# A change to a kernel

A Trainium2 kernel in raw Bass. Each change is traced through the code before it is run; then its result is given, and at the end why.

## The inputs

From the reference program:

~~~python
D_MODEL = 1024
BATCH = 1
SEQ = 256
DEPTH = 2
N_MIXERS = 4
GRID_W = 64
CONV_K = 5
NORM_EPS = 1e-6
GDN_HEADS = 8
GDN_DK = 128
GDN_DV = 128
GDN_CHUNK = 64
GDN_QK = GDN_HEADS * GDN_DK
GDN_V = GDN_HEADS * GDN_DV
GDN_CONV_CH = 2 * GDN_QK + GDN_V
GDN_IN = GDN_CONV_CH + GDN_V + 4 * GDN_HEADS
SSD_INNER = 2 * D_MODEL
SSD_HEADDIM = 64
SSD_HEADS = SSD_INNER // SSD_HEADDIM
SSD_GROUPS = 4
SSD_STATE = 128
SSD_CHUNK = 64
SSD_BC = SSD_GROUPS * SSD_STATE
SSD_CONV_CH = SSD_INNER + 2 * SSD_BC
SSD_IN = SSD_INNER + SSD_CONV_CH + 2 * SSD_HEADS
SWA_HEADS = 16
SWA_KV_HEADS = 4
SWA_HEADDIM = 64
SWA_WINDOW = 128
SWA_IN = (SWA_HEADS + 2 * SWA_KV_HEADS) * SWA_HEADDIM
SWA_OUT = SWA_HEADS * SWA_HEADDIM
ROPE_THETA = 10000.0
NA_HEADS = 16
NA_HEADDIM = 64
NA_ROWS = 8
NA_COLS = 16
NA_WIDTH = NA_HEADS * NA_HEADDIM
NA_IN = 3 * NA_WIDTH
PEER_HEADS = 8
PEER_NKEYS = 128
PEER_EXPERTS = PEER_NKEYS * PEER_NKEYS
PEER_QDIM = 256
PEER_HALF = PEER_QDIM // 2
PEER_TOPK = 16
~~~

The reference program's inputs, by name, type and shape:

~~~text
x: float32 [1, 256, 1024]
norm_mix: float32 [2, 1024]
norm_ffn: float32 [2, 1024]
norm_final: float32 [1024]
gdn_w_in: float32 [1, 1024, 4128]
gdn_conv: float32 [1, 5, 3072]
gdn_a_log: float32 [1, 2, 8]
gdn_dt_bias: float32 [1, 2, 8]
gdn_norm: float32 [1, 128]
gdn_w_out: float32 [1, 1024, 1024]
ssd_w_in: float32 [1, 1024, 5184]
ssd_conv: float32 [1, 5, 3072]
ssd_conv_b: float32 [1, 3072]
ssd_a_log: float32 [1, 2, 32]
ssd_dt_bias: float32 [1, 2, 32]
ssd_d: float32 [1, 32]
ssd_norm: float32 [1, 2048]
ssd_w_out: float32 [1, 2048, 1024]
swa_w_in: float32 [0, 1024, 1536]
swa_sink: float32 [0, 16]
swa_w_out: float32 [0, 1024, 1024]
na_w_in: float32 [0, 1024, 3072]
na_rpb: float32 [0, 16, 15, 31]
na_w_out: float32 [0, 1024, 1024]
peer_w_q: float32 [2, 1024, 2048]
peer_keys: float32 [2, 8, 2, 128, 128]
peer_u: float32 [2, 16384, 1024]
peer_v: float32 [2, 16384, 1024]
~~~

## The kernel

This version passes the check below. Parts that the changes do not touch are left out, as marked.

~~~python
from contextlib import ExitStack
import numpy as np
import concourse.bass as bass
from concourse import mybir
F32 = mybir.dt.float32
F32R = mybir.dt.float32r
U32 = mybir.dt.uint32
ALU = mybir.AluOpType
ACT = mybir.ActivationFunctionType
AX = mybir.AxisListType
P = 128
D = 1024
KD = D // P
T = 256
NT = T // P
EPS = 1e-6
TAPS = 5
GH = 8
GC = 3 * GH
# ... lines 20 to 22 left out
SH = 32
SP_ = 64
SG = 4
SR = SH // SG
SI = SH * SP_
SX = SI // P
SC = SX + 2 * SG
PH = 8
HP = 2 * PH
TOPK = 16
NEG = -3.0e38
# ... lines 34 to 39 stand in the diff
    levels = []
    for flip in (False, True):
        for level in range(LEVELS):
            b = 1 << level
            hi, lo = (j, i) if flip else (i, j)
            levels.append((hi // b % 2 == 1) & (lo // b == hi // b - 1))
    return [np.stack([np.asarray(r, np.float32) for r in m], axis=1) for m in (rows, levels)]
C_EYE, C_UPI, C_LOI, C_ONE, C_IOTA, C_ALL = range(6)
def weight_stream(a):
# ... lines 49 to 51 left out
    order += [(("gq", m), a["gdn_qkv"][m]) for m in range(GC)]
# ... lines 53 to 59 left out
    order += [(("sx", m), a["ssd_xbc"][m]) for m in range(SC)]
# ... lines 61 to 65 left out
def hybrid_encoder(nc, a, out):
    order, at, tables = weight_stream(a)
    ctx = ExitStack()
    with ctx:
# ... lines 70 to 73 left out
        PS = [ctx.enter_context(nc.psum_tensor(f"bank{i}", [P, 512], F32)) for i in range(8)]
        def cutter(tensor, size):
            at_column = [0]
            def take(*shape, dt=None):
                n = int(np.prod(shape))
                v = tensor[:, at_column[0]:at_column[0] + n]
                at_column[0] += n
                assert at_column[0] <= size, at_column
                if dt is not None:
                    v = v.bitcast(dt)
                if len(shape) > 1:
                    names = "abcd"[:len(shape)]
                    v = v.rearrange(f"p ({' '.join(names)}) -> p {' '.join(names)}", **dict(zip(names, shape)))
                return v
# ... lines 88 to 90 left out
        def flat(v, names):
            return v.rearrange(f"p {names} -> p ({names})")
# ... lines 93 to 98 left out
        arena = sb("arena", [P, P * T])
# ... lines 100 to 102 left out
        h_junk = arena[:, 18432:18432 + D]
        last_gain = ring[:, 0, :]
        ident = const[:, C_EYE, :]
        upper = const[:, C_UPI, :]
        lower = const[:, C_LOI, :]
        ones = const[:, C_ONE, :]
# ... lines 109 to 115 left out
        g_conv = tiny(GC, TAPS)
        g_bias, g_alog, g_nega = (tiny(2 * GH) for _ in range(3))
        g_z, g_mx, g_ab, g_g, g_beta, g_gc, g_gt, g_wx, g_eg, g_egq = (g_tiny(NT, 2 * GH) for _ in range(10))
        take = cutter(work, 2304)
        levels = take(LEVELS * P).bitcast(mybir.dt.float16).rearrange("p (l d) -> p l d", d=P)
        g_wg = take(KD, 4 * GH)
        g_gain = take(1, P)
        take = cutter(arena, P * T)
        g_feat = take(GC, T)
        g_tok = take(NT, GC, P)
        g_siluz = take(NT, D)
        g_AT = take(GSYS, P)
        g_T = take(GSYS, P)
# ... lines 129 to 136 stand in the diff
        g_mask = g_tok[:, 0, 0:GH, :]
        g_vn = g_T
        g_kS = g_Y[:, 0:16, :]
        g_S = g_Y[:, 16:32, :]
# ... lines 141 to 144 left out
        s_conv = tiny(SC, TAPS)
        s_cbias = tiny(SC)
        s_wg = work[:, 0:KD * 2 * SH].rearrange("p (k c) -> p k c", k=KD)
        s_bias, s_alog, s_nega, s_D = tiny(2 * SH), tiny(2 * SH), tiny(2 * SH), tiny(SH)
        s_dt, s_da, s_ac, s_nac = (tiny(NT, 2 * SH) for _ in range(4))
        over_g = cutter(g_scratch, 512)
        s_z, s_mx, s_ab = (over_g(NT, 2 * SH) for _ in range(3))
        s_ss, s_ms, s_root, s_inv, s_new, s_rstd = (tiny(NT, SG) for _ in range(6))
        take = cutter(arena, P * T)
        s_feat = take(SC, T)
        s_tok = take(NT, SI)
        s_siluz = take(NT, SI)
# ... lines 157 to 163 stand in the diff
        s_junk = take(512)
        s_gain = arena[:, 25600:25600 + SI]
        take = cutter(arena, P * T)
        take(EARLY * T)
        p_qT = take(HP, T)
        p_s = take(NT, HP, P)
        p_cand = take(NT * PH, TOPK * TOPK)
        p_kT = flat(p_cand, "h k")[:, 0:HP * P].rearrange("p (h k) -> p h k", h=HP)
        p_hot = flat(p_qT, "h t").rearrange("p (h k) -> p h k", h=NT * PH)
# ... lines 173 to 182 left out
        p_map = arena[:, :].rearrange("p (i t) -> p i t", i=P)
        take = cutter(work, 2304)
        p_T = take(3, T)
        p_A = take(8, P)
        p_B = [flat(v[:, :, :], "s t").rearrange("p (s d) -> p s d", s=4) for v in p_ag]
# ... lines 188 to 190 left out
        row = [flat(p[0:SH, :, :], "s t") for p in p_ag]
        pick = sb("pick", [SH, SH], F32R)[:, :]
        x_loaded, small_loaded, gain_loaded = sem("x_loaded"), sem("small_loaded"), sem("gain_loaded")
# ... lines 194 to 200 left out
            "squares", "mean", "root", "h", "hT_psum", "hT"))
        row_hi, row_lo, picks, n_hTlo, oT_lo, keys_loaded, s_wg_loaded = sem("row_hi"), sem("row_lo"), sem("picks"), sem("n_hT_lo"), sem("oT_lo"), sem("keys_loaded"), sem("s_wg_loaded")
# ... lines 203 to 212 stand in the diff
        N_SMALL = 11
        block = ctx.enter_context(nc.Block())
# ... lines 215 to 256 left out
        def _(pe):
            def mm(o, w, r, first=True, last=True):
                return pe.matmul(o, w, r, start=first, stop=last)
# ... lines 260 to 304 left out
            def by_channel(name, bank, fresh=None):
                columns(PS[bank][:, 0:T], at[name], fresh=fresh)
            def out_row(name, k, tiles):
                rows_of(at[(name, k)], lambda p, t: hT[p][:, k % KD, t * P:(t + 1) * P], k == 0, k == tiles - 1)
            def spread_row(bank, h, heads):
                w = pick[0:heads, h:h + 1].to_broadcast([heads, P])
                mm(bank[:, :], w, row[0][0:heads, :], True, False)
                return mm(bank[:, :], w, row[1][0:heads, :], False, True)
            def gate_logits(o, wg, k, t):
                mm(o, hT[0][:, k, t * P:(t + 1) * P].bitcast(F32), wg[:, k, :], k == 0, False)
                return mm(o, hT[1][:, k, t * P:(t + 1) * P].bitcast(F32), wg[:, k, :], False, k == KD - 1)
            def gdn():
                for hf in range(2):
                    by_token(("gz", hf), 4 + 2 * hf, None if hf else 0)
# ... lines 319 to 354 stand in the diff
                        for t in range(NT):
                            last = pe.transpose(PS[4 + gi % 4][:, (2 * e + t) * P:(2 * e + t + 1) * P],
                                                g_tok[:, t, 2 * gi + e, :], ident)
# ... lines 358 to 364 stand in the diff
                    spread_row(PS[h % 2], h, GH).then_inc(SEM["g_bc"], 1)
                    if h == 0:
                        pe.wait_ge(SEM["g_cumsb"], 1)
# ... lines 368 to 375 left out
                def y_step(n):
# ... lines 377 to 380 left out
                    if n - 2 >= GB:
                        pe.wait_ge(SEM["g_Y"], n - 2 - GB + 1)
# ... lines 383 to 386 left out
                def z_step(n):
                    level, b = divmod(n, GB)
                    pe.wait_ge(SEM["g_Y"], n - GB + 1)
# ... lines 390 to 463 left out
            def ssd():
                await_h(2, KD - 1)
# ... lines 466 to 505 stand in the diff
                        last = mm(PS[6 + g % 2][:, st * T:(st + 1) * T], s_feat[:, SX + g, st * P:(st + 1) * P],
                                  s_feat[:, SX + SG + g, :])
                    last.then_inc(SEM["s_cbps"], 1)
# ... lines 509 to 515 stand in the diff
                    spread_row(PS[h % 2], h, SH).then_inc(SEM["s_bc"], 1)
                def y_head(h):
                    g, b = h // SR, 2 + 2 * (h // SR % 2)
# ... lines 519 to 521 left out
                    o = slice(h % SR * SP_, (h % SR + 1) * SP_)
# ... lines 523 to 527 left out
                def gate_half(h):
                    nb, q, kk = h // SR, h // 2 % (KD // 2), h % 2
                    k = 2 * q + kk
                    if k == 0:
                        pe.wait_ge(SEM["s_zs" if nb else "s_cb"], 2 * nb if nb else SG)
# ... lines 533 to 538 left out
                for h in range(SH):
                    gate_half(h)
                    if h + 1 < SH:
# ... lines 542 to 644 left out
        def _(dve):
            chain = [0]
            def link(ins):
                chain[0] += 1
                ins.then_inc(dve_chain, 1)
                dve.wait_ge(dve_chain, chain[0])
# ... lines 651 to 654 left out
            def polish(ms, root, inv, new, rstd, signal=None):
                link(dve.reciprocal(inv, root))
                link(dve.tensor_tensor(new, inv, inv, ALU.mult))
                link(dve.tensor_tensor(new, new, ms, ALU.mult))
                link(dve.tensor_scalar(new, new, -0.5, 1.5, ALU.mult, ALU.add))
                link(dve.tensor_tensor(rstd, inv, new, ALU.mult))
            def norm_stats(i):
                dve.wait_ge(n_sq, 2 * (i + 1))
                dve.tensor_scalar(n_ms, n_ss, 1.0 / D, EPS, ALU.mult, ALU.add).then_inc(n_mean, 1)
                dve.wait_ge(n_rooted, i + 1)
                polish(n_ms, n_root, n_inv, n_new, n_rstd)
            def norm(i):
# ... lines 667 to 669 left out
                for k in range(KD):
                    if k % 2 == 0:
                        dve.wait_ge(n_hT, KD * i + k + 2)
                    dve.scalar_tensor_tensor(hT[1][:, k, :], PS[k // 2][:, (k % 2) * T:(k % 2 + 1) * T], norm_w[:, i, k:k + 1],
# ... lines 674 to 680 stand in the diff
                b = gi % 4
                dve.tensor_tensor(hT[1][:, 2 * b:2 * b + 2, :], PS[b][:, :].rearrange("p (e t) -> p e t", e=2),
                                  hT[0][:, 2 * b:2 * b + 2, :].bitcast(F32), ALU.subtract).then_inc(oT_lo, 1)
# ... lines 684 to 686 left out
            def rest_of_half(n, hf, it=0, step=0):
                dve.wait_ge(hi_ready, it * step + (2 * n + hf + 1))
                s = (2 * n + hf) % SPLIT
                dve.tensor_tensor(w_part[1][:, s, :], ring[:, n % RING, hf * 512:(hf + 1) * 512],
                                  w_part[0][:, s, :].bitcast(F32), ALU.subtract).then_inc(lo_ready, 1)
            def residual(last_unit):
                dve.wait_ge(half_used, 2 * (last_unit + 1))
                for t in range(NT):
# ... lines 695 to 717 stand in the diff
                dve.wait_ge(SEM["g_gact"], 1)
                link(dve.tensor_tensor(g_z, g_mx, g_ab, ALU.add))
                dve.scalar_tensor_tensor(g_g, g_z, -1.0, rows(g_nega, NT), ALU.mult, ALU.mult).then_inc(SEM["g_gg"], 1)
# ... lines 721 to 735 stand in the diff
                dve.wait_ge(SEM["g_sqsum"], GH)
                dve.tensor_scalar(g_ms, g_ss, 1.0, EPS, ALU.mult, ALU.add).then_inc(SEM["g_mean"], 1)
                dve.wait_ge(SEM["g_root"], 1)
                polish(g_ms, g_root, g_inv, g_new, g_rstd)
                dve.wait_ge(SEM["g_toksb"], 12)
# ... lines 741 to 744 left out
                dve.wait_ge(SEM["g_exps"], 2)
                link(dve.tensor_scalar(g_egq, g_eg, P ** -0.5, None, ALU.mult))
                def decay(h):
                    dve.wait_ge(SEM["g_bc"], h + 1)
                    tmp = g_tmp[:, 2 * (h % 2):2 * (h % 2) + 2, :]
                    for c in range(NT):
                        lo = slice(c * P, (c + 1) * P)
                        dve.tensor_scalar(g_E[:, h, lo], PS[h % 2][:, lo], g_gc[:, c, h:h + 1], 0.0, ALU.subtract, ALU.min)
                        last = dve.tensor_scalar(tmp[:, c, :], PS[h % 2][:, T + c * P:T + (c + 1) * P],
                                                 g_gc[:, c, GH + h:GH + h + 1], 0.0, ALU.subtract, ALU.min)
                    last.then_inc(SEM["g_dexp"], 1)
                    dve.wait_ge(SEM["g_dexp"], h + 1)
                    dve.tensor_tensor(g_E[:, h, :], g_E[:, h, :], flat(tmp, "c d"), ALU.add).then_inc(SEM["g_logE"], 1)
                def system_rows(h):
                    dve.wait_ge(SEM["g_kq"], h + 1)
                    dve.wait_ge(SEM["g_E"], h + 1)
                    bank = PS[2 + h % 2]
# ... lines 762 to 770 left out
                dve.wait_ge(SEM["g_betas"], 1)
# ... lines 772 to 776 left out
                for n in range(LEVELS * GB):
                    level, b = divmod(n, GB)
                    TTb = g_TT[:, 4 * b:4 * b + 4, :]
                    def bank(i):
                        return PS[i][:, :].rearrange("p (s d) -> p s d", s=4)
                    if level == 0:
                        dve.wait_ge(SEM["g_mask"], n + 1)
                        dve.tensor_tensor(TTb, rows(ident, 4), g_mask[:, 4 * (n % 2):4 * (n % 2) + 4, :],
                                          ALU.subtract).then_inc(SEM["g_TT"], 1)
                        continue
                    dve.wait_ge(SEM["g_Zps"], n - GB + 1)
                    dve.tensor_tensor(TTb, TTb, bank(6 + n % 2), ALU.subtract).then_inc(SEM["g_TT"], 1)
# ... lines 789 to 791 left out
                def bank(i):
# ... lines 793 to 796 left out
                for q4 in range(4):
                    dve.wait_ge(SEM["g_U0"], q4 + 1)
                    dve.tensor_tensor(vn(q4, q4 // 2), bank(q4), quad(g_beta, q4, q4 // 2), ALU.mult).then_inc(SEM["g_vn0"], 1)
                for q4 in range(4):
# ... lines 801 to 804 left out
                    link(dve.tensor_tensor(vp, bank(q4), quad(g_eg, q4, c), ALU.mult))
                    dve.tensor_tensor(vp, g_tok[:, c, 2 * GH + h0:2 * GH + h0 + 4, :], vp, ALU.subtract).then_inc(SEM["g_v1"], 1)
                for q4 in range(4):
                    dve.tensor_tensor(g_inter[:, 4 * q4:4 * q4 + 4, :], bank(4 + q4), quad(g_egq, q4, 1 - q4 // 2),
                                      ALU.mult).then_inc(SEM["g_int"], 1)
                for q4 in range(4):
                    dve.wait_ge(SEM["g_U1"], q4 + 1)
                    dve.tensor_tensor(vn(q4, 1 - q4 // 2), bank(q4), quad(g_beta, q4, 1 - q4 // 2), ALU.mult).then_inc(SEM["g_vn1"], 1)
                dve.wait_ge(SEM["g_int"], 4)
                ss, ms, root, inv, new, rstd = (v[:, 0, :] for v in (g_ss, g_ms, g_root, g_inv, g_new, g_rstd))
                for t in range(NT):
                    for b in (2 * t, 2 * t + 1):
                        dve.wait_ge(SEM["g_Ops"], b + 1)
                        q = (1 - t) * GH + 4 * (b % 2)
                        dve.tensor_tensor(g_o[:, 4 * b:4 * b + 4, :], bank(4 + b), g_inter[:, q:q + 4, :], ALU.add).then_inc(SEM["g_O"], 1)
                    s = slice(t * GH, (t + 1) * GH)
                    dve.wait_ge(SEM["g_osum"], t + 1)
                    dve.tensor_scalar(ms[:, s], ss[:, s], 1.0 / P, EPS, ALU.mult, ALU.add).then_inc(SEM["g_omean"], 1)
                    dve.wait_ge(SEM["g_oroot"], t + 1)
                    polish(ms[:, s], root[:, s], inv[:, s], new[:, s], rstd[:, s])
                    link(dve.tensor_tensor(g_o[:, s, :], g_o[:, s, :], wide(rstd[:, s], P), ALU.mult))
                    if t == 0:
                        dve.wait_ge(SEM["g_gz"], 2)
                    v = flat(g_o[:, s, :], "s d")
                    dve.tensor_tensor(v, v, g_siluz[:, t, :], ALU.mult).then_inc(o_ready, 1)
                for gi in range(4):
# ... lines 831 to 839 stand in the diff
                dve.wait_ge(SEM["s_gact"], 1)
                link(dve.tensor_tensor(s_dt, s_mx, s_ab, ALU.add))
                dve.scalar_tensor_tensor(s_da, s_dt, -1.0, rows(s_nega, NT), ALU.mult, ALU.mult).then_inc(SEM["s_da"], 1)
# ... lines 843 to 856 stand in the diff
                    for st in range(NT):
                        v = PS[6 + g % 2][:, st * T + st * P:st * T + (st + 1) * P]
                        w = PS[6 + g % 2][:, st * T + (1 - st) * P:st * T + (2 - st) * P]
                        dve.tensor_tensor(s_CB[:, g, st, 0, :], v, upper, ALU.mult)
                        dve.tensor_tensor(s_CB[:, g, st, 1, :], v, lower, ALU.mult)
# ... lines 862 to 864 left out
                def decay(h):
                    dve.wait_ge(SEM["s_bc"], h + 1)
                    if h >= 2:
                        dve.wait_ge(SEM["s_mv"], h - 1)
                    for st in range(NT):
                        for d in range(2):
                            last = dve.tensor_scalar(s_E[:, h % 2, st, d, :], PS[h % 2][:, d * T + st * P:d * T + (st + 1) * P],
                                                     s_ac[:, st, d * SH + h:d * SH + h + 1], 0.0, ALU.subtract, ALU.min)
                    last.then_inc(SEM["s_d"], 1)
                def weigh(h):
# ... lines 875 to 878 left out
                    for st in range(NT):
                        for d in range(2):
                            last = dve.scalar_tensor_tensor(
                                s_M[:, h % 2, st, d, :], s_CB[:, g, st, d, :], s_dt[:, st, d * SH + h:d * SH + h + 1],
                                s_E[:, h % 2, st, d, :], ALU.mult, ALU.mult)
                    last.then_inc(SEM["s_mv"], 1)
                def group_out(g):
                    for lt in range(NT):
                        dve.wait_ge(SEM["s_yps"], SR * (g + 1))
                        v = slice(g * 512, (g + 1) * 512)
                        if lt == 0:
                            dve.wait_ge(SEM["s_skip"], SR * (g + 1))
                        dve.tensor_tensor(s_y[:, lt, v], PS[2 + 2 * (g % 2) + lt][:, :], s_skip[:, lt, v], ALU.add).then_inc(SEM["s_y"], 1)
# ... lines 892 to 904 left out
                for t in range(NT):
                    v = s_y[:, t, (SG - 1) * 512:]
                    dve.wait_ge(SEM["s_y"], NT * (SG - 1) + t + 1)
                    dve.wait_ge(SEM["s_zs"], NT * (SG - 1) + t + 1)
                    dve.tensor_tensor(v, v, s_siluz[:, t, (SG - 1) * 512:], ALU.mult).then_inc(SEM["s_yg"], 1)
                dve.wait_ge(SEM["s_ss"], NT * SG)
                dve.tensor_scalar(s_ms, s_ss, 1.0 / 512, EPS, ALU.mult, ALU.add).then_inc(SEM["s_mean"], 1)
# ... lines 912 to 932 left out
            def route(lyr):
# ... lines 934 to 951 left out
                dve.tensor_tensor(p_gate, p_best, p_best[:, :, 0:1].to_broadcast([P, NT * PH, TOPK]),
                                  ALU.subtract).then_inc(SEM["p_ex"], 1)
# ... lines 954 to 1000 left out
            def experts(lyr):
# ... lines 1002 to 1004 left out
                def parts(i, v, it=0, tiles=0):
                    link_in_loop(dve.tensor_copy(p_ag[0][:, i % 2, :], v), it, tiles, P * lyr + i)
                    dve.tensor_tensor(p_ag[1][:, i % 2, :], v, p_ag[0][:, i % 2, :].bitcast(F32),
                                      ALU.subtract).then_inc(SEM["p_ag"], 1)
                def link_in_loop(ins, it, tiles, count):
                    ins.then_inc(SEM["p_ag_hi"], 1)
                    dve.wait_ge(SEM["p_ag_hi"], it * tiles + (count + 1))
                def early(i, it=0, tiles=0):
                    if tiles or i >= 2:
                        dve.wait_ge(half_used, it * 8 + 2 * (n1 + i - 1))
                    row = flat(p_map[:, bass.ds(it * tiles + i, 1), :], "i t") if tiles else p_map[:, i, :]
                    parts(i, row, it, tiles)
                def late(i, it=0, tiles=0):
                    dve.wait_ge(SEM["p_gelu"], it * tiles + (P * lyr + i + 1))
                    row = flat(p_map[:, bass.ds(it * tiles + i, 1), :], "i t") if tiles else p_map[:, i, :]
                    v = p_act[:, i % 2, :]
                    dve.tensor_tensor(v, v, row, ALU.mult).then_inc(SEM["p_gated"], 1)
# ... lines 1022 to 1064 left out
            for t in range(NT):
                ins = dve.scalar_tensor_tensor(x_sb[:, t, :], x_sb[:, t, :], n_rstd[:, t:t + 1], last_gain, ALU.mult, ALU.mult)
            ins.then_inc(SEM["finished"], 1)
        @block.scalar
        def _(act):
            def copy(o, i, scale=1.0):
                return act.activation(o, i, ACT.Copy, scale=scale)
            def split_half(n, hf, it=0, step=0):
# ... lines 1073 to 1078 left out
                copy(w_part[0][:, (2 * n + hf) % SPLIT, :], ring[:, n % RING, hf * 512:(hf + 1) * 512]).then_inc(hi_ready, 1)
# ... lines 1080 to 1092 left out
            def norm(i):
# ... lines 1094 to 1098 left out
                    split(1)
                    act.wait_ge(const_loaded, 32)
                for k in range(KD):
# ... lines 1102 to 1108 stand in the diff
                act.wait_ge(exps, n)
                return act.activation(ab, ab, ACT.Ln, bias=1.0)
            def gdn():
                for hf in range(2):
                    for q in range(KD // 2):
                        split(at[("gz", hf, q)] + 2)
                    act.wait_ge(half_used, 2 * (at[("gz", hf, 3)] + 1))
                    for t in range(NT):
# ... lines 1117 to 1135 stand in the diff
                    if m >= 7 and m % 2 and (m - 7) // 2 < GH:
                        gi = (m - 7) // 2
                        act.wait_ge(SEM["g_toksb"], gi + 1)
# ... lines 1139 to 1145 left out
                silu(GC - 1)
                act.wait_ge(SEM["g_cumsb"], 1)
                act.activation(g_eg, g_gc, ACT.Exp).then_inc(SEM["g_exps"], 1)
                act.activation(g_wx, g_gt, ACT.Exp).then_inc(SEM["g_exps"], 1)
# ... lines 1150 to 1152 left out
                for gi in range(GH):
                    act.wait_ge(SEM["g_backps"], gi + 1)
                    copy(g_feat[:, 2 * gi:2 * gi + 2, :], PS[4 + gi % 4][:, :].rearrange("p (e t) -> p e t", e=2)).then_inc(SEM["g_backsb"], 1)
# ... lines 1156 to 1158 left out
                def T_out(n):
                    act.wait_ge(SEM["g_Tps"], n + 1)
                    t = 4 * (n % GB)
                    copy(g_T[:, t:t + 4, :], PS[4 + n % 2][:, :].rearrange("p (s d) -> p s d", s=4)).then_inc(SEM["g_T"], 1)
                for n in range(3, LEVELS * GB):
                    b = n % GB
                    if n >= GB:
                        act.wait_ge(SEM["g_Yps"], n - GB + 1)
                        copy(g_Y[:, 4 * b:4 * b + 4, :], PS[n % 2][:, :].rearrange("p (s d) -> p s d", s=4)).then_inc(SEM["g_Y"], 1)
                    if n - 3 < (LEVELS - 1) * GB:
                        T_out(n - 3)
                for q4 in range(4):
                    act.wait_ge(SEM["g_S1ps"], q4 + 1)
                    copy(g_S[:, 4 * q4:4 * q4 + 4, :], PS[4 + q4][:, :].rearrange("p (s d) -> p s d", s=4)).then_inc(SEM["g_S1"], 1)
                for t in range(NT):
# ... lines 1174 to 1179 left out
                    s = slice(t * GH, (t + 1) * GH)
                    act.activation(g_root[:, 0, s], g_ms[:, 0, s], ACT.Sqrt).then_inc(SEM["g_oroot"], 1)
                for b in range(4):
                    act.wait_ge(oT_psum, b + 1)
                    copy(hT[0][:, 2 * b:2 * b + 2, :], PS[b][:, :].rearrange("p (e t) -> p e t", e=2)).then_inc(oT_ready, 1)
                for k in range(GH):
                    split(at[("go", k)] + 2)
            def ssd():
                act.activation(s_nega, s_alog, ACT.Exp)
                act.wait_ge(SEM["s_gateb"], 1)
                softplus_tail(s_ab, SEM["s_gexp"], 1).then_inc(SEM["s_gact"], 1)
# ... lines 1191 to 1203 stand in the diff
                silu(SC - 1)
                act.wait_ge(SEM["s_cum"], 1)
                rows_out(SH)
                act.wait_ge(SEM["s_nac"], 1)
                act.wait_ge(SEM["s_toksb"], SX // 2)
                def group_gate(g):
                    act.wait_ge(half_used, 2 * (at[("sz", g, 3)] + 1))
                    for t in range(NT):
                        act.activation(s_siluz[:, t, g * 512:(g + 1) * 512], PS[6 + t][:, :], ACT.Silu).then_inc(SEM["s_zs"], 1)
                def group_squares(g):
                    for t in range(NT):
                        act.wait_ge(SEM["s_yg"], 2 * g + t + 1)
# ... lines 1216 to 1218 left out
                for h in range(SH):
# ... lines 1220 to 1223 left out
                    act.activation(s_E[:, h % 2, 0, 2, :], PS[h % 2][:, P:2 * P], ACT.Exp, bias=s_nac[:, 0, h:h + 1])
                    act.activation(s_E[:, h % 2, 1, 2, :], PS[h % 2][:, T:T + P], ACT.Exp, bias=s_nac[:, 1, SH + h:SH + h + 1])
                    v = s_E[:, h % 2, :, 0:2, :].rearrange("p t e d -> p t (e d)")
                    act.activation(v, v, ACT.Exp).then_inc(SEM["s_e"], 1)
                    o = slice(h * SP_, (h + 1) * SP_)
                    copy(s_skip[:, :, o], s_tok[:, :, o], s_D[:, h:h + 1]).then_inc(SEM["s_skip"], 1)
# ... lines 1230 to 1238 left out
                def y_out(gi):
                    act.wait_ge(oT_psum, 4 + gi + 1)
                    b = gi % 4
                    copy(hT[0][:, 2 * b:2 * b + 2, :], PS[b][:, :].rearrange("p (e t) -> p e t", e=2)).then_inc(oT_ready, 1)
# ... lines 1243 to 1248 left out
            def route(lyr):
                for m in range(HP):
                    split_half(at[("pq", lyr, m)] + 2, 0)
                    act.wait_ge(half_used, 2 * (at[("pq", lyr, m)] + 1))
                    copy(p_qT[:, m, :], PS[4 + m % 2][:, 0:T]).then_inc(SEM["p_q"], 1)
                    split_half(at[("pq", lyr, m)] + 2, 1)
                for g in range(8):
                    t, first_head = g // 2 % 2, 8 * (g // 4) + 4 * (g % 2)
                    act.wait_ge(SEM["p_sps"], 8 * lyr + g + 1)
                    copy(p_s[:, t, first_head:first_head + 4, :], PS[2 + g % 4][:, :].rearrange("p (e k) -> p e k", e=4)).then_inc(SEM["p_s"], 1)
# ... lines 1259 to 1333 left out
        def _(pool):
# ... lines 1335 to 1347 left out
            def rest_of_unit(n, it=0, step=0):
                for hf in range(2):
                    pool.wait_ge(hi_ready, it * step + (2 * n + hf + 1))
                    s = (2 * n + hf) % SPLIT
                    pool.tensor_tensor(w_part[1][:, s, :], ring[:, n % RING, hf * 512:(hf + 1) * 512],
                                       w_part[0][:, s, :].bitcast(F32), ALU.subtract).then_inc(lo_ready, 1)
# ... lines 1354 to 1356 left out
            def early_experts(lyr, start):
# ... lines 1358 to 1361 left out
                def squares(it, q, first):
# ... lines 1363 to 1366 left out
                    pool.tensor_tensor(v, rows(iota, 2), key, ALU.subtract).then_inc(SEM["p_dist"], 1)
# ... lines 1368 to 1380 left out
            pool.wait_ge(SEM["g_zs"], 4)
# ... lines 1382 to 1402 left out
            for c in range(NT):
                pool.tensor_tensor(g_tok[:, c, 0:GH, :], QE[:, :, c, :], rows(upper, GH), ALU.mult).then_inc(SEM["g_P"], 1)
                pool.tensor_tensor(g_PTb[:, :, c, :], QE[:, :, c, :], rows(lower, GH), ALU.mult).then_inc(SEM["g_P"], 1)
# ... lines 1406 to 1409 left out
            pool.dma_start(s_wg, a["ssd_gates"]).then_inc(s_wg_loaded, 16)
            pool.wait_ge(lo_ready, 2 * at[("sx", 0)])
            rest_of_units(at[("sx", 0)], at[("sz", 0, 2)])
            pool.wait_ge(SEM["s_silued"], SC)
            pool.dma_start(s_gain, a["ssd_norm"].partition_broadcast(P)).then_inc(gain_loaded, 16)
            for h in range(SH):
# ... lines 1416 to 1423 left out
                pool.wait_ge(SEM["s_mv"], h + 1)
                m = s_M[:, h % 2]
                pool.tensor_tensor(m[:, :, 0, :], m[:, :, 0, :], m[:, :, 1, :], ALU.add).then_inc(SEM["s_m"], 1)
                if h > SR and h % SR == 4:
                    g = h // SR - 1
                    for t in range(NT):
                        pool.wait_ge(SEM["s_zs"], 2 * g + t + 1)
                        pool.wait_ge(SEM["s_y"], 2 * g + t + 1)
                        v = s_y[:, t, g * 512:(g + 1) * 512]
                        pool.tensor_tensor(v, v, s_siluz[:, t, g * 512:(g + 1) * 512], ALU.mult).then_inc(SEM["s_yg"], 1)
# ... lines 1434 to 1437 left out
def layout(i):
# ... lines 1439 to 1442 left out
    def by_channel(w):
        n = w.shape[1] // P
        return c(w.reshape(KD, P, n, P).transpose(2, 1, 0, 3).reshape(n, P, D))
    def gates(w):
        return c(w.reshape(KD, P, -1).transpose(1, 0, 2))
    def taps(w):
# ... lines 1449 to 1483 left out
~~~

## The check

Each version is built for the chip and then run in the instruction-level simulator with its race detector on. The run must end, and the outputs must be finite and agree with the reference within bounds. A version can fail by a data race, a semaphore race, a deadlock, NaN or inf, wrong values, a read of memory that it has not written, or a refusal by the build. The simulator fills memory that was never written with NaN and refuses most reads of bytes that still belong to an earlier tile.

## Change 1, to the kernel above

~~~diff
--- before.py
+++ after.py
@@ -34,6 +34,7 @@
 RING = 4
 SPLIT = 4
 EARLY = 56
+CONV_BANKS = 3
 def host_constants():
     j, i = np.arange(P)[:, None], np.arange(P)[None, :]
     rows = [j == i, j <= i, j >= i, np.ones((P, P)), np.broadcast_to(i, (P, P))]
@@ -129,8 +130,7 @@
         g_TT = take(GSYS, P)
         g_Y = take(GSYS, P)
         spare = take(2048)
-        g_pad = flat(g_Y, "s d")[:, 0:4 * 260].rearrange("p (s w) -> p s w", s=4)
-        g_acc = flat(g_Y, "s d")[:, 1040:1040 + 4 * T].rearrange("p (s w) -> p s w", s=4)
+        g_acc = flat(g_Y, "s d")[:, 0:4 * T].rearrange("p (s w) -> p s w", s=4)
         g_E = g_feat[:, 2 * GH:3 * GH, :]
         g_tmp = g_Y[:, 0:16, :]
         g_PTb = spare.rearrange("p (h c d) -> p h c d", h=GH, c=NT)
@@ -157,7 +157,6 @@
         s_y = take(NT, SI)
         s_skip = take(NT, SI)
         s_CB = take(SG, NT, 3, P)
-        s_pad = take(4, 260)
         s_acc = take(4, T)
         s_E = take(2, NT, 3, P)
         s_M = take(2, NT, 3, P)
@@ -203,10 +202,10 @@
         x_added = sem("x_added")
         oT_psum, oT_ready, o_ready = sem("oT_psum"), sem("oT_ready"), sem("o_ready")
         SEM = {s: sem(s) for s in (
-            "g_gate_ps g_zs g_pads g_padded g_conved g_silued g_gateb g_gact g_gexp g_gg g_betas g_cum g_cumsb g_exps "
+            "g_gate_ps g_zs g_centred g_conved g_silued g_gateb g_gact g_gexp g_gg g_betas g_cum g_cumsb g_exps "
             "g_tokps g_toksb g_sqsum g_mean g_root g_qk g_backps g_backsb g_bc g_dexp g_logE g_E g_kq g_QE g_A g_P g_mask g_Yps g_Y "
             "g_Zps g_TT g_Tps g_T g_kS g_U0 g_vn0 g_S1ps g_S1 g_RQ g_v1 g_int g_U1 g_vn1 g_Ops g_O g_osum g_omean g_oroot g_gz "
-            "s_gate_ps s_gateb s_gexp s_pads s_mv s_yg s_zs s_padded s_conved s_silued s_gact s_da s_cum s_nac s_tokps s_toksb s_skip "
+            "s_gate_ps s_gateb s_gexp s_mv s_yg s_zs s_centred s_conved s_silued s_gact s_da s_cum s_nac s_tokps s_toksb s_skip "
             "s_cbps s_cb s_bc s_d s_e s_off s_m s_yps s_y s_ss s_mean s_root "
             "p_q p_sps p_s p_ex p_exd p_key p_Tps p_Tsb p_hot p_hotS p_hotB p_dist p_sq p_mapps p_map p_mul p_gelu p_gated p_ag_hi p_ag "
             "finished stored").split()}
@@ -319,36 +318,41 @@
                 pe.wait_ge(small_loaded, 16 * N_SMALL)
                 for t in range(NT):
                     for k in range(KD):
-                        last = gate_logits(PS[2][:, t * 32:(t + 1) * 32], g_wg, k, t)
+                        last = gate_logits(PS[3][:, t * 32:(t + 1) * 32], g_wg, k, t)
                 last.then_inc(SEM["g_gate_ps"], 1)
                 def turn_tok(gi):
                     pe.wait_ge(SEM["g_silued"], 2 * gi + 2)
                     if gi == 0:
                         pe.wait_ge(SEM["g_zs"], 4)
-                    if gi >= 4:
-                        pe.wait_ge(SEM["g_toksb"], gi - 3)
+                    if gi >= 3:
+                        pe.wait_ge(SEM["g_toksb"], gi - 2)
                     for t in range(NT):
                         for e in range(2):
-                            last = pe.transpose(PS[4 + gi % 4][:, (2 * t + e) * P:(2 * t + e + 1) * P],
+                            last = pe.transpose(PS[4 + gi % 3][:, (2 * t + e) * P:(2 * t + e + 1) * P],
                                                 g_feat[:, 2 * gi + e, t * P:(t + 1) * P], ident)
                     last.then_inc(SEM["g_tokps"], 1)
+                def decay_sums():
+                    pe.wait_ge(SEM["g_gg"], 1)
+                    for c in range(NT):
+                        mm(PS[3][:, c * 16:c * 16 + 8], upper, g_g[:, c, 0:8])
+                        mm(PS[3][:, c * 16 + 8:c * 16 + 16], lower, g_g[:, c, 8:16])
+                        mm(PS[3][:, 32 + c * 16:48 + c * 16], ones, g_g[:, c, :])
+                        mm(PS[7][0:GH, c * P:(c + 1) * P], g_g[:, c, 0:8], upper)
+                        last = mm(PS[7][0:GH, T + c * P:T + (c + 1) * P], g_g[:, c, 8:16], lower)
+                    last.then_inc(SEM["g_cum"], 1)
                 for m in range(GC):
-                    if m >= 2:
-                        pe.wait_ge(SEM["g_padded"], m - 1)
-                    by_channel(("gq", m), m % 2)
+                    if m >= CONV_BANKS:
+                        pe.wait_ge(SEM["g_conved"], m - CONV_BANKS + 1)
+                    by_channel(("gq", m), m % CONV_BANKS)
                     if m >= 3 and m % 2:
                         turn_tok((m - 3) // 2)
-                pe.wait_ge(SEM["g_gg"], 1)
-                for c in range(NT):
-                    mm(PS[3][:, c * 16:c * 16 + 8], upper, g_g[:, c, 0:8])
-                    mm(PS[3][:, c * 16 + 8:c * 16 + 16], lower, g_g[:, c, 8:16])
-                    mm(PS[3][:, 32 + c * 16:48 + c * 16], ones, g_g[:, c, :])
-                    mm(PS[2][0:GH, c * P:(c + 1) * P], g_g[:, c, 0:8], upper)
-                    last = mm(PS[2][0:GH, T + c * P:T + (c + 1) * P], g_g[:, c, 8:16], lower)
-                last.then_inc(SEM["g_cum"], 1)
+                    if m == 6:
+                        decay_sums()
                 turn_tok(11)
                 for gi in range(GH):
                     pe.wait_ge(SEM["g_qk"], gi // 2 + 1)
+                    if gi == 3:
+                        pe.wait_ge(row_lo, 1)
                     if gi >= 4:
                         pe.wait_ge(SEM["g_backsb"], gi - 3)
                     for e in range(2):
@@ -358,7 +362,7 @@
                     last.then_inc(SEM["g_backps"], 1)
                 pe.wait_ge(picks, 1)
                 pe.wait_ge(row_lo, 1)
-                pe.wait_ge(SEM["g_padded"], GC)
+                pe.wait_ge(SEM["g_conved"], GC)
                 for h in range(GH):
                     if h >= 2:
                         pe.wait_ge(SEM["g_dexp"], h - 1)
@@ -466,40 +470,45 @@
                 pe.wait_ge(s_wg_loaded, 16)
                 for t in range(NT):
                     for k in range(KD):
-                        last = gate_logits(PS[2][:, t * 64:(t + 1) * 64], s_wg, k, t)
+                        last = gate_logits(PS[3][:, t * 64:(t + 1) * 64], s_wg, k, t)
                 last.then_inc(SEM["s_gate_ps"], 1)
                 def turn_tok(gi):
                     pe.wait_ge(SEM["s_silued"], 2 * gi + 2)
-                    if gi >= 4:
-                        pe.wait_ge(SEM["s_toksb"], gi - 3)
+                    if gi >= 3:
+                        pe.wait_ge(SEM["s_toksb"], gi - 2)
                     for t in range(NT):
                         for e in range(2):
-                            last = pe.transpose(PS[4 + gi % 4][:, (2 * t + e) * P:(2 * t + e + 1) * P],
+                            last = pe.transpose(PS[4 + gi % 3][:, (2 * t + e) * P:(2 * t + e + 1) * P],
                                                 s_feat[:, 2 * gi + e, t * P:(t + 1) * P], ident)
                     last.then_inc(SEM["s_tokps"], 1)
+                def decay_sums():
+                    pe.wait_ge(SEM["s_da"], 1)
+                    f, r = slice(0, SH), slice(SH, 2 * SH)
+                    mm(PS[3][:, 0:32], upper, s_da[:, 0, f])
+                    mm(PS[3][:, 64:96], ones, s_da[:, 0, f], True, False)
+                    mm(PS[3][:, 64:96], upper, s_da[:, 1, f], False, True)
+                    mm(PS[3][:, 96:128], lower, s_da[:, 1, r])
+                    mm(PS[3][:, 32:64], ones, s_da[:, 1, r], True, False)
+                    mm(PS[3][:, 32:64], lower, s_da[:, 0, r], False, True)
+                    mm(PS[7][0:SH, 0:P], s_da[:, 0, f], upper)
+                    mm(PS[7][0:SH, P:2 * P], s_da[:, 0, f], ones, True, False)
+                    mm(PS[7][0:SH, P:2 * P], s_da[:, 1, f], upper, False, True)
+                    mm(PS[7][0:SH, 2 * P:3 * P], s_da[:, 1, r], ones, True, False)
+                    mm(PS[7][0:SH, 2 * P:3 * P], s_da[:, 0, r], lower, False, True)
+                    mm(PS[7][0:SH, 3 * P:4 * P], s_da[:, 1, r], lower).then_inc(SEM["s_cum"], 1)
                 for m in range(SC):
-                    if m >= 2:
-                        pe.wait_ge(SEM["s_padded"], m - 1)
-                    by_channel(("sx", m), m % 2)
+                    if m >= CONV_BANKS:
+                        pe.wait_ge(SEM["s_conved"], m - CONV_BANKS + 1)
+                    by_channel(("sx", m), m % CONV_BANKS)
                     if m >= 3 and m % 2 and (m - 3) // 2 < SX // 2:
                         turn_tok((m - 3) // 2)
-                pe.wait_ge(SEM["s_da"], 1)
-                f, r = slice(0, SH), slice(SH, 2 * SH)
-                mm(PS[3][:, 0:32], upper, s_da[:, 0, f])
-                mm(PS[3][:, 64:96], ones, s_da[:, 0, f], True, False)
-                mm(PS[3][:, 64:96], upper, s_da[:, 1, f], False, True)
-                mm(PS[3][:, 96:128], lower, s_da[:, 1, r])
-                mm(PS[3][:, 32:64], ones, s_da[:, 1, r], True, False)
-                mm(PS[3][:, 32:64], lower, s_da[:, 0, r], False, True)
-                mm(PS[2][0:SH, 0:P], s_da[:, 0, f], upper)
-                mm(PS[2][0:SH, P:2 * P], s_da[:, 0, f], ones, True, False)
-                mm(PS[2][0:SH, P:2 * P], s_da[:, 1, f], upper, False, True)
-                mm(PS[2][0:SH, 2 * P:3 * P], s_da[:, 1, r], ones, True, False)
-                mm(PS[2][0:SH, 2 * P:3 * P], s_da[:, 0, r], lower, False, True)
-                mm(PS[2][0:SH, 3 * P:4 * P], s_da[:, 1, r], lower).then_inc(SEM["s_cum"], 1)
+                    if m == 6:
+                        decay_sums()
                 pe.wait_ge(SEM["s_silued"], SC)
                 pe.wait_ge(SEM["s_toksb"], SX // 2)
                 for g in range(SG):
+                    if g == 1:
+                        pe.wait_ge(row_lo, 2)
                     if g >= 2:
                         pe.wait_ge(SEM["s_cb"], g - 1)
                     for st in range(NT):
@@ -509,7 +518,7 @@
                 pe.wait_ge(picks, 2)
                 pe.wait_ge(row_lo, 2)
                 pe.wait_ge(SEM["s_nac"], 1)
-                pe.wait_ge(SEM["s_padded"], SC)
+                pe.wait_ge(SEM["s_conved"], SC)
                 def spread(h):
                     if h >= 2:
                         pe.wait_ge(SEM["s_e"], h - 1)
@@ -674,7 +683,7 @@
                                              hT[0][:, k, :].bitcast(F32), ALU.mult, ALU.subtract).then_inc(n_hTlo, 1)
             def rest_of_rows(i, heads):
                 dve.wait_ge(row_hi, i + 1)
-                dve.tensor_tensor(row[1][0:heads, :], PS[2][0:heads, :], row[0][0:heads, :].bitcast(F32),
+                dve.tensor_tensor(row[1][0:heads, :], PS[7][0:heads, :], row[0][0:heads, :].bitcast(F32),
                                   ALU.subtract).then_inc(row_lo, 1)
             def rest_of_oT(base, gi):
                 dve.wait_ge(oT_ready, base + gi + 1)
@@ -695,23 +704,22 @@
                     for hf in range(2):
                         v = x_sb[:, t, hf * 512:(hf + 1) * 512]
                         dve.tensor_tensor(v, PS[4 + 2 * t + hf][:, :], v, ALU.add).then_inc(x_added, 1)
-            def conv(m, pad, acc, taps, padded, conved, silued):
-                dve.wait_ge(padded, m + 1)
-                if m >= 4:
-                    dve.wait_ge(silued, m - 3)
-                o = acc[:, m % 4, :]
-                link(dve.tensor_scalar(o, pad[:, m % 4, 0:T], taps[:, m, 0:1], None, ALU.mult))
-                for j in range(1, TAPS):
-                    ins = dve.scalar_tensor_tensor(o, pad[:, m % 4, j:j + T], taps[:, m, j:j + 1], o, ALU.mult, ALU.add)
+            def conv(m, acc, taps, centred, conved):
+                dve.wait_ge(centred, m + 1)
+                bank = PS[m % CONV_BANKS]
+                for j in (0, 1, 3, 4):
+                    s = j - TAPS // 2
+                    lo, hi = max(0, -s), T - max(0, s)
+                    o = acc[:, m % 4, lo:hi]
+                    ins = dve.scalar_tensor_tensor(o, bank[:, lo + s:hi + s], taps[:, m, j:j + 1], o, ALU.mult, ALU.add)
                     if j < TAPS - 1:
                         link(ins)
                     else:
                         ins.then_inc(conved, 1)
             def gdn():
-                dve.memset(flat(g_pad, "s w"), 0.0).then_inc(SEM["g_pads"], 1)
                 dve.wait_ge(SEM["g_gate_ps"], 1)
                 dve.wait_ge(small_loaded, 16 * N_SMALL)
-                logits = PS[2][:, 0:64].rearrange("p (t c) -> p t c", t=NT)
+                logits = PS[3][:, 0:64].rearrange("p (t c) -> p t c", t=NT)
                 link(dve.tensor_tensor(g_z, logits[:, :, 0:16], rows(g_bias, NT), ALU.add))
                 link(dve.tensor_scalar(g_mx, g_z, 0.0, None, ALU.max))
                 dve.scalar_tensor_tensor(g_ab, g_mx, -2.0, g_z, ALU.mult, ALU.add).then_inc(SEM["g_gateb"], 1)
@@ -721,15 +729,16 @@
                 def tok_copy(gi):
                     dve.wait_ge(SEM["g_tokps"], gi + 1)
                     dve.tensor_copy(g_tok[:, :, 2 * gi:2 * gi + 2, :],
-                                    PS[4 + gi % 4][:, :].rearrange("p (t e d) -> p t e d", t=NT, e=2)
+                                    PS[4 + gi % 3][:, :].rearrange("p (t e d) -> p t e d", t=NT, e=2)
                                     ).then_inc(SEM["g_toksb"], 1)
                 for m in range(GC):
-                    conv(m, g_pad, g_acc, g_conv, SEM["g_padded"], SEM["g_conved"], SEM["g_silued"])
+                    conv(m, g_acc, g_conv, SEM["g_centred"], SEM["g_conved"])
                     if m >= 5 and m % 2:
                         tok_copy((m - 5) // 2)
-                dve.wait_ge(SEM["g_cum"], 1)
-                link(dve.tensor_copy(flat(g_gc, "t c"), PS[3][:, 0:32]))
-                dve.tensor_tensor(flat(g_gt, "t c"), PS[3][:, 32:64], flat(g_gc, "t c"), ALU.subtract).then_inc(SEM["g_cumsb"], 1)
+                    if m == 8:
+                        dve.wait_ge(SEM["g_cum"], 1)
+                        link(dve.tensor_copy(flat(g_gc, "t c"), PS[3][:, 0:32]))
+                        dve.tensor_tensor(flat(g_gt, "t c"), PS[3][:, 32:64], flat(g_gc, "t c"), ALU.subtract).then_inc(SEM["g_cumsb"], 1)
                 rest_of_rows(0, GH)
                 tok_copy(10)
                 tok_copy(11)
@@ -831,9 +840,8 @@
                     rest_of_oT(0, gi)
                 residual(at[("go", GH - 1)])
             def ssd():
-                dve.memset(flat(s_pad, "s w"), 0.0).then_inc(SEM["s_pads"], 1)
                 dve.wait_ge(SEM["s_gate_ps"], 1)
-                logits = PS[2][:, 0:128].rearrange("p (t c) -> p t c", t=NT)
+                logits = PS[3][:, 0:128].rearrange("p (t c) -> p t c", t=NT)
                 link(dve.tensor_tensor(s_z, logits, rows(s_bias, NT), ALU.add))
                 link(dve.tensor_scalar(s_mx, s_z, 0.0, None, ALU.max))
                 dve.scalar_tensor_tensor(s_ab, s_mx, -2.0, s_z, ALU.mult, ALU.add).then_inc(SEM["s_gateb"], 1)
@@ -843,14 +851,15 @@
                 def tok_copy(gi):
                     dve.wait_ge(SEM["s_tokps"], gi + 1)
                     dve.tensor_copy(s_tok[:, :, gi * T:(gi + 1) * T],
-                                    PS[4 + gi % 4][:, :].rearrange("p (t w) -> p t w", t=NT)).then_inc(SEM["s_toksb"], 1)
+                                    PS[4 + gi % 3][:, :].rearrange("p (t w) -> p t w", t=NT)).then_inc(SEM["s_toksb"], 1)
                 for m in range(SC):
-                    conv(m, s_pad, s_acc, s_conv, SEM["s_padded"], SEM["s_conved"], SEM["s_silued"])
+                    conv(m, s_acc, s_conv, SEM["s_centred"], SEM["s_conved"])
                     if m >= 5 and m % 2 and (m - 5) // 2 < SX // 2:
                         tok_copy((m - 5) // 2)
-                dve.wait_ge(SEM["s_cum"], 1)
-                link(dve.tensor_copy(flat(s_ac, "t c"), PS[3][:, 0:128]))
-                dve.tensor_scalar(s_nac, s_ac, -1.0, None, ALU.mult).then_inc(SEM["s_nac"], 1)
+                    if m == 8:
+                        dve.wait_ge(SEM["s_cum"], 1)
+                        link(dve.tensor_copy(flat(s_ac, "t c"), PS[3][:, 0:128]))
+                        dve.tensor_scalar(s_nac, s_ac, -1.0, None, ALU.mult).then_inc(SEM["s_nac"], 1)
                 rest_of_rows(1, SH)
                 for g in range(SG):
                     dve.wait_ge(SEM["s_cbps"], g + 1)
@@ -1102,7 +1111,7 @@
                     act.wait_ge(n_hTps, 4 * i + k // 2 + 1)
                     copy(hT[0][:, k, :], PS[k // 2][:, (k % 2) * T:(k % 2 + 1) * T], norm_w[:, i, k:k + 1]).then_inc(n_hT, 1)
             def rows_out(heads):
-                copy(row[0][0:heads, :], PS[2][0:heads, :]).then_inc(row_hi, 1)
+                copy(row[0][0:heads, :], PS[7][0:heads, :]).then_inc(row_hi, 1)
                 copy(pick, const[0:SH, C_EYE, 0:SH]).then_inc(picks, 1)
             def softplus_tail(ab, exps, n):
                 act.activation(ab, ab, ACT.Exp).then_inc(exps, 1)
@@ -1117,19 +1126,16 @@
                         act.activation(g_siluz[:, t, hf * 512:(hf + 1) * 512], PS[4 + 2 * hf + t][:, :], ACT.Silu).then_inc(SEM["g_zs"], 1)
                 act.wait_ge(small_loaded, 16 * N_SMALL)
                 act.wait_ge(SEM["g_gateb"], 1)
-                act.activation(g_beta, PS[2][:, 0:64].rearrange("p (t c) -> p t c", t=NT)[:, :, 16:32], ACT.Sigmoid).then_inc(SEM["g_betas"], 1)
+                act.activation(g_beta, PS[3][:, 0:64].rearrange("p (t c) -> p t c", t=NT)[:, :, 16:32], ACT.Sigmoid).then_inc(SEM["g_betas"], 1)
                 act.activation(g_nega, g_alog, ACT.Exp)
                 softplus_tail(g_ab, SEM["g_gexp"], 1).then_inc(SEM["g_gact"], 1)
                 def silu(m):
                     act.wait_ge(SEM["g_conved"], m + 1)
                     act.activation(g_feat[:, m, :], g_acc[:, m % 4, :], ACT.Silu).then_inc(SEM["g_silued"], 1)
-                act.wait_ge(SEM["g_pads"], 1)
                 for m in range(GC):
                     split_half(at[("gq", m)] + 2, 0)
                     act.wait_ge(half_used, 2 * (at[("gq", m)] + 1))
-                    if m >= 4:
-                        act.wait_ge(SEM["g_conved"], m - 3)
-                    copy(g_pad[:, m % 4, 2:2 + T], PS[m % 2][:, 0:T]).then_inc(SEM["g_padded"], 1)
+                    copy(g_acc[:, m % 4, :], PS[m % CONV_BANKS][:, 0:T], g_conv[:, m, 2:3]).then_inc(SEM["g_centred"], 1)
                     split_half(at[("gq", m)] + 2, 1)
                     if m:
                         silu(m - 1)
@@ -1191,13 +1197,10 @@
                 def silu(m):
                     act.wait_ge(SEM["s_conved"], m + 1)
                     act.activation(s_feat[:, m, :], s_acc[:, m % 4, :], ACT.Silu, bias=s_cbias[:, m:m + 1]).then_inc(SEM["s_silued"], 1)
-                act.wait_ge(SEM["s_pads"], 1)
                 for m in range(SC):
                     split_half(at[("sx", m)] + 2, 0)
                     act.wait_ge(half_used, 2 * (at[("sx", m)] + 1))
-                    if m >= 4:
-                        act.wait_ge(SEM["s_conved"], m - 3)
-                    copy(s_pad[:, m % 4, 2:2 + T], PS[m % 2][:, 0:T]).then_inc(SEM["s_padded"], 1)
+                    copy(s_acc[:, m % 4, :], PS[m % CONV_BANKS][:, 0:T], s_conv[:, m, 2:3]).then_inc(SEM["s_centred"], 1)
                     split_half(at[("sx", m)] + 2, 1)
                     if m:
                         silu(m - 1)
~~~

### Trace

1. Hunks in order, without judgement.
   - `CONV_BANKS = 3` is new.
   - GDN: `g_pad` goes, and `g_acc` moves to the start of `g_Y`.
   - SSD arena: `s_pad = take(4, 260)` goes, so later cuts shift.
   - Semaphores: `*_pads` and `*_padded` are replaced by `*_centred`.
   - PE gdn: gate logits move PS[2] to PS[3], token transposes use PS[4..6], decay sums move to m == 6 with rows in PS[7], channel projections rotate PS[0..2], and a `row_lo` wait is added at gi == 3.
   - PE ssd: the same, with a `row_lo` wait at g == 1. Both `spread_row` guards become `conved`.
   - DVE: `rest_of_rows` reads PS[7], `conv` reads PSUM directly, and the cum copies move to m == 8.
   - ACT: `rows_out` reads PS[7], and the centre tap comes from a scaled copy.

2. Convolution arithmetic. The old form was acc[t] = sum of taps[j]·x[t+j-2] with zero padding. The new form takes j = 2 from `copy(g_acc[:, m % 4, :], PS[m % CONV_BANKS][:, 0:T], g_conv[:, m, 2:3])`.
   - j=0: s=-2, output 2:256, input 0:254.
   - j=1: output 1:256, input 0:255.
   - j=3: output 0:255, input 1:256.
   - j=4: output 0:254, input 2:256.
   Lengths match and the bounds hold. The first three are linked and the last increments `conved`. One PSUM tensor input to VectorE is within the limit of one that the Trainium skill's PSUM page gives. ACT waited on `small_loaded` before the taps are read.

3. Bank rotation. Can PE overwrite a bank still being read? At m=3 it waits `g_conved` ≥ 1, so conv(0) has finished with PS[0]. At m=12 it waits ≥ 10, which is conv(9), also PS[0]. At m=23 it waits ≥ 21, which is conv(20), PS[2]. The ACT read of the same bank precedes conv through `centred`. No two engines share a bank here.

4. Accumulator slots. `copy` at m=4 overwrites slot 0, whose DVE writes ended before silu(0), since silu waits `g_conved`. silu(0) and the copy are both on ACT. A cross-engine chain orders them: PE ran turn_tok(0) at m=3, waiting `g_silued` ≥ 2, before by_channel(4), whose `half_used` ACT awaits. For m=5, silu(1) is covered by that same wait. In SSD the last trips, m=20..23, have no such `turn_tok` wait; the chain there runs from ACT's `hi_ready` through Pool's `lo_ready` and PE to the `half_used` that ACT awaits.

5. Token transposes. turn_tok(gi) writes PS[4+gi%3] after `toksb` ≥ gi-2, which is tok_copy(gi-3), the same bank. For gi=3 that copy is gi=0, run by DVE at m=5, while PE reaches turn_tok(3) at m=9. There is no cycle. The final pair uses PS[5] and PS[6].

6. Decay sums. PE at m=6 waits `g_gg`, produced by DVE before its conv loop, after `g_gact`. ACT issued the sigmoid read of PS[3] before that tail, so PS[3] is free. PS[7] was last read by the fourth g_siluz activation; turn_tok(0) waited `g_zs` ≥ 4. DVE waits `g_cum` at m=8, issued by PE at m=6. That does not block: PE at m=6 needs `g_conved` ≥ 4 only. In SSD, `s_da` likewise precedes DVE's loop, and 64:96 and 32:64 are each two adjacent matmuls, so no `first_mm` cuts into an open group.

7. PS[7] readers. Backward gi=3 writes PS[7] after `row_lo` ≥ 1. DVE runs `rest_of_rows(0, GH)` before tok_copy(10), so that increment comes before `g_qk`. In SSD g=1 waits `row_lo` ≥ 2, and `rest_of_rows(1, SH)` needs ACT's `rows_out(SH)`, which waits only for conv and cum. g=0 on PS[6] is independent. No deadlock appears. The gdn call of `rows_out` stands in an unprinted line.

8. GDN memory. `g_acc` is `g_Y` columns 0:1024 and `g_tmp` covers 0:2048. DVE's decay(0) waits `g_bc`, issued after turn_tok(11) waited `g_silued` ≥ 24, so silu(23) has finished reading.

9. SSD arena, summed in columns with SC=24, SI=2048, NT=2, SG=4.
   - s_feat: 0:6144
   - s_tok: to 10240
   - s_siluz: to 14336
   - s_y: to 18432
   - s_skip: to 22528
   - s_CB, 4·2·3·128 = 3072: to 25600
   - before: s_pad 25600:26640, s_acc 26640:27664, s_E from 27664
   - after: s_acc 25600:26624, s_E 26624:28160, s_M 28160:29696, s_junk to 30208
   Nothing overflows. However, `s_gain = arena[:, 25600:25600 + SI]` is a fixed range, 25600:27648, and is unchanged. Before, it covered only s_pad and part of s_acc, both dead after the convolutions. Now it covers s_acc and the first 1024 of the 1536 columns of `s_E`: all of buffer 0 (26624:27392) and 256 columns of buffer 1.

10. Is that overlap ordered by anything? Pool does `pool.wait_ge(SEM["s_silued"], SC)` and then `pool.dma_start(s_gain, a["ssd_norm"].partition_broadcast(P)).then_inc(gain_loaded, 16)`, then goes straight to the head loop. DVE's `decay(h)` waits only `s_bc` ≥ h+1 and, from h=2, `s_mv`, then writes `s_E[:, h % 2, st, d, :]`. ACT then writes plane 2 and exponentiates planes 0:2 in place, and `weigh` reads them. No printed wait in `decay` involves `gain_loaded`. Even a wait on it at the start would leave later s_E writes over the gain before its final use, since the gain is meant to survive the 32 heads. The old layout needed only the `s_silued` guard, and that guard no longer covers the new occupant.

11. Could the DMA finish first through some chain? `s_bc` comes from PE, which waits `s_silued`, `s_toksb`, `s_cb`, `picks`, `row_lo`, `s_nac` and `s_conved`, none of which follows the gain DMA's completion. Pool's later `s_m` increments follow the DMA's issue only, not its landing. The DMA write and DVE's writes to 26624:27648 are therefore unordered. The values would also be damaged: gains overwritten by decays, or decays by gains.

12. Weighing. The conv rewrite, bank rotation and moved sums close on their waits. The removed 1040 columns slide `s_E` under the hard-coded `s_gain`, on every schedule without an ordering edge. The race detector should meet this when head 0 or 1 of the SSD writes `s_E` against the gain DMA, before any output comparison. The expected result is a data race.

Verdict before the run: it fails with a data race (chance of passing: 4 in 100).

### Result

The version failed with a data race.

~~~text
RaceCondition: Single-core race (core 0)
WRITE(arena) without proper synchronization with prior op WRITE(arena) that updates gain_loaded to 16, but this WRITE only waited on gain_loaded >= 0. The prior op is SDMA packets on SWDGE queue 0 (qPoolDynamic) engines 0,1,2,3,4,5,6,7,8,9,10,11,12,13,14,15 (#13 on engine 0).
Prior Instruction I-13118 :  PL DMACopy wait:S[s_silued]>=24 out=[dt.float32@arena_set+25600:[[32768, 128], [1, 2048]]] in=[dt.float32@in_ssd_norm_set:[[0, 128], [1, 2048]]] queue=qPoolDynamic mode=Copy oob_is_err=True cce_op=AluOpType.bypass single_packet=False ant_dge_precooked=False  update:S[gain_loaded]+=16
Current Instruction I-8490 : DVE TensorScalarPtr wait:S[s_bc]>=1 out=[dt.float32@arena_set+26624:[[32768, 128], [1, 128]]] in=[dt.float32@bank0_set:[[512, 128], [1, 128]], dt.float32@small_set+1350:[[1660, 128], [1, 1]], 0] op0=AluOpType.subtract reverse0=False op1=AluOpType.min reverse1=False apply_transpose=False is_tensor_scalar_addr=False is_scalar_tensor_tensor=False is_tensor_tensor_scan=False negate_second_output=False 
~~~

## Trying a fix

Steps 9 and 10 found it. The prior write is Pool's `s_gain` DMA, arena+25600 for 2048 columns; the current one is DVE's `decay(0)` at 26624, the moved `s_E`. A repair must start `s_E` at 27648 or later, keeping the gain over dead `s_acc`.

~~~diff
--- before.py
+++ after.py
@@ -159,4 +159,5 @@
         s_CB = take(SG, NT, 3, P)
         s_acc = take(4, T)
+        take(4, T)
         s_E = take(2, NT, 3, P)
         s_M = take(2, NT, 3, P)
~~~

The skipped 1024 columns put `s_E` at 27648, exactly where `s_gain` ends. `s_M` then starts at 29184 and `s_junk` ends at 31232, inside 32768. The gain overlaps only `s_acc`, which the `s_silued` wait protects. The run had reached head 0, so the new convolution waits held that far. Later PSUM reuse and the output comparison remain the risk. Chance of passing: 90 in 100.

The patched version passed the check.

The pass confirms that, with `s_E` starting at 27648, the DMA no longer meets it; the chip was not run. The patch cures the fault and adds no wait. It gives back 1024 of the 1040 freed columns. "A repair must start `s_E` at 27648 or later" is too strong: by the printed cuts, a gain at 30208:32256, behind `s_junk`, would also fit (not run). The hard-coded 25600 stays fragile and is worth tying to the cutter.

## Why change 1 failed

The deciding rule comes from the message and from the Trainium skill's DMA page: data has landed only at the full completion count, so a write to the same bytes that is meant to follow the DMA is safe from it once it is ordered after that count. A write that is meant to come first must have finished before the DMA is issued. In the earlier kernel the fixed range met only `s_pad` and part of `s_acc`, with `s_E` from 27664, and `s_silued` guarded both.

On a chip. It would be harmed too: even if the DMA lands first, the decays overwrite gains (not run; the gain's final read is left out).

The trace in hindsight. The forecast was right, by the real cause. Step 9 decided it by adding the arena columns against the fixed `s_gain`; steps 10 and 11 found no wait on `gain_loaded`. Step 7 rested partly on left-out lines, where `g_qk` is raised and where gdn calls `rows_out`; step 10's claim that the gain must survive all heads rests on a left-out read. The order of `s_acc` reuse in step 4, the bank rotation in step 3 and the moved sums in step 6 are settled for the simulator only, since the patched version keeps them and passes.

To carry over. When a buffer is removed from a cutter sequence, recompute the ranges after it and compare them with each view of the same arena that has hard-coded columns. For every new overlap, look for an order between the two users' accesses. Where one is a DMA, it is enough that either the other user has finished before the DMA is issued, as `s_silued` ensures for `s_acc`, or its accesses are ordered after the DMA's full completion count. Look also for later writes that would land before the data's last read.
